# A change to a kernel

A Trainium2 kernel in raw Bass. Each change is traced through the code before it is run; then its result is given, and at the end why.

## The inputs

From the reference program:

~~~python
D_MODEL = 1024
BATCH = 1
SEQ = 256
DEPTH = 2
HEAD_DIM = 64
MEM_DIM = D_MODEL // 4
MEM_HEADS = MEM_DIM // HEAD_DIM
MEM_LEN = 256
FOX_DIM = D_MODEL - MEM_DIM
FOX_HEADS = FOX_DIM // HEAD_DIM
CONV_DIM = D_MODEL - MEM_DIM
CONV_WIDTH = 31
Q_BLOCK = 128
D_FF = ((8 * D_MODEL // 3 + 127) // 128) * 128
N_EXPERTS = 8
TOP_K = 2
EXPERT_FF = 7 * D_MODEL // 2
EXPERT_BLOCK = 128
N_FOX = (DEPTH + 1) // 2
N_CONV = DEPTH // 2
EPS = 1e-6
NEG_INF = -1e30
DEPTH_2 = 1
CHUNK = 64
N_DIFF_HEADS = 4
N_SB_HEADS = 8
DIFF_WIDTH = N_DIFF_HEADS * 2 * HEAD_DIM
SB_WIDTH = N_SB_HEADS * HEAD_DIM
MIX_WIDTH = DIFF_WIDTH + SB_WIDTH
IN_WIDTH = 3 * MIX_WIDTH
D_FF_2 = 4 * D_MODEL
ROPE_THETA = 10000.0
NORM_EPS = 1e-6
N_MOD = 6
_drawn_inputs = setup_inputs
def setup_inputs(seed=0):
    out = dict(first_inputs(seed))
    for name, value in second_inputs(seed + 1).items():
        if name != "x":
            out[name + "_2"] = value
    return out
def setup_inputs(seed=0):
    import zlib
    import numpy as np
    out = dict(_drawn_inputs(seed))
    spreads = {}
    factors = {'norm_mix': 3.631,
     'norm_mem': 8.0,
     'g_mq': 8.0,
     'g_mk': 8.0,
     'fox_g_q': 8.0,
     'fox_g_k': 7.895,
     'conv_b_in': 3.987,
     'conv_dw_b': 3.052,
     'conv_ln_g': 4.541,
     'conv_ln_b': 5.178,
     'ada_b_2': 3.416,
     'mix_norm_g_2': 8.0,
     'lambda_q1_2': 8.0,
     'lambda_k1_2': 8.0,
     'lambda_k2_2': 8.0,
     'diff_subln_g_2': 158.892,
     'ffn_norm_g_2': 18.603,
     'final_norm_g_2': 23.795}
    for name, (base, spread) in spreads.items():
        noise = np.random.default_rng([zlib.crc32(name.encode()), seed]).standard_normal(out[name].shape)
        drawn = base * np.exp(spread * noise) if base else spread * noise
        out[name] = __import__('jax').numpy.asarray(drawn.astype(out[name].dtype))
    for name, factor in factors.items():
        out[name] = (out[name] * factor).astype(out[name].dtype)
    return out
~~~

## The kernel

This version passes the check below. Parts that the changes do not touch are left out, as marked.

~~~python
from contextlib import ExitStack
import numpy as np
import concourse.bass as bass
from concourse import mybir
F32 = mybir.dt.float32
F32R = mybir.dt.float32r
I32 = mybir.dt.int32
U32 = mybir.dt.uint32
ALU = mybir.AluOpType
ACT = mybir.ActivationFunctionType
AX_X = mybir.AxisListType.X
P = 128
D = 1024
KT = D // P
T = 256
TT = T // P
# ... lines 17 to 21 left out
CONV = 768
CT = CONV // P
TAPS = 31
PAD = TAPS - 1
# ... lines 26 to 30 left out
E = 8
EFF = 3584
EFT = EFF // P
CAP = 128
EXTRA = 3
MAXBLK = E + EXTRA
# ... lines 37 to 44 left out
C_ID, C_HEAD, C_ONES = 0, P, 2 * P
C_EPS = 3 * P
C_ROT = C_EPS + 1
# ... lines 48 to 110 left out
def with_modulation(order):
    out, n = [], 0
    for name in order:
        out.append(name)
        if name[0] == "d" and n < ADA_UNITS:
            per = 3 if int(name[1:]) % 3 == 0 else 2
# ... lines 117 to 126 left out
UNITS = UNITS_A + UNITS_B
NUMBER = {name: n for n, name in enumerate(UNITS)}
SPLIT = [name for name in UNITS if not name.startswith("ada")]
POS = {name: p for p, name in enumerate(SPLIT)}
QK_UNITS = ["mk0", "mq0", "fq0", "fq1", "fq2", "fk0", "fk1", "fk2", "mk1", "mq1"]
U0 = len(UNITS_A)
POS0 = len([name for name in UNITS_A if name in POS])
# ... lines 134 to 140 stand in the diff
        self.fills, self.drains, self.at = [0] * 8, [0] * 8, {}
    def add(self, name, bank, own_signal=False, own_drain=False):
        assert name not in self.at, name
        self.at[name] = (bank, self.fills[bank] + 1, self.drains[bank])
        if not own_drain:
            self.drains[bank] += 1
        if not own_signal:
            self.fills[bank] += 1
def build(nc, x_dram, mem_dram, c_dram, cst_dram, cols_dram, main_dram, moe_dram, out):
    ctx = ExitStack()
    with ctx:
        def sb(name, shape, dt=F32):
            return ctx.enter_context(nc.sbuf_tensor(name, shape, dt))
        sems = {}
        def sem(name):
            if name not in sems:
                sems[name] = ctx.enter_context(nc.semaphore(name))
            return sems[name]
# ... lines 159 to 165 left out
        hT = sb("hT", [P, KT, T])
        big = sb("big", [P, 8192])
# ... lines 168 to 176 left out
        nmx = sb("nmx", [P, 3, TT])
        ssum = sb("ssum", [P, 3, TT])
        rsum = sb("rsum", [P, 3, TT])
        gq8 = sb("gq8", [P, 3])
        mod = sb("mod", [P, 48])
        gs = sb("gs", [P, 2, KT])
        lam = sb("lam", [P, 8])
        mx8 = sb("mx8", [P, TT, 8])
        ix8 = sb("ix8", [P, TT, 8], U32)
        lg = sb("lg", [P, TT, E])
# ... lines 187 to 192 stand in the diff
        pexp = sb("pexp", [P, 32])
        etab = sb("etab", [1, 16], I32)
        nbt = sb("nbt", [1, 2], I32)
        warm_out = sb("warm_out", [P, 12])
        def cc(at, n=P):
            return cst[:, at:at + n]
        ident, headones, ones, rot = cc(C_ID), cc(C_HEAD), cc(C_ONES), cc(C_ROT)
# ... lines 200 to 202 left out
        def view(at, a, b, base=None):
            return (big if base is None else base)[:, at:at + a * b].rearrange("p (a b) -> p a b", a=a)
# ... lines 205 to 207 left out
        mem0 = view(0, KT, T)
        x_sq = big[:, 6144:8192]
        upad = view(0, CT, PAD + T)
        cacc = view(1792, CT, T)
        abuf = view(3328, CT, T)
        mem1 = view(3328, KT, T)
        q1 = view(4864, 2, T)
        mkz1 = view(5376, MEM_HEADS, T)
        mv1 = view(6400, TT, MEM)
        c_row = big[:, 6400:6400 + D]
# ... lines 218 to 223 stand in the diff
        scat_b = big[:, 5632:5632 + T]
        sb_l = view(2048, 4, 3 * P)
        normed = view(0, KT, T, sqz)
        selh = sqz[:, 0:FOX_HEADS * P].rearrange("p (h m) -> p h m", h=FOX_HEADS)
        negc = sqz[:, FOX_HEADS * P:FOX_HEADS * P + T]
        xgh = flat(xh)[:, 0:KT * CAP].rearrange("p (a b) -> p a b", a=KT)
        xgl = flat(xl)[:, 0:KT * CAP].rearrange("p (a b) -> p a b", a=KT)
        sg = att_p
        sb_b = view(0, 4, 3 * P, sqz)
# ... lines 233 to 235 left out
        sb_a = att_flat[:, 768:1536].rearrange("p (a b) -> p a b", a=2)
        def pair_of(t, j):
            return t[:, 2 * j:2 * j + 2, :].rearrange("p a b -> p (a b)")
# ... lines 239 to 244 stand in the diff
        S.add("nsum0", 6)
        product("mk0", 0)
# ... lines 247 to 263 left out
        def add_maps(kinds):
            first = len(maps)
# ... lines 266 to 321 left out
        for j in range(4):
            S.add(f"ztok{j}", j)
        S.add("mcum", 5)
        S.add("krow", 4)
        for j in range(2):
            S.add(f"gather{j}", MOE_BANK[f"G{j}"][0], own_drain=True)
# ... lines 328 to 334 stand in the diff
        for j, name in enumerate(WIN):
            product(name, (1 + j) % 4)
# ... lines 337 to 364 left out
        def bank(name):
            return ps[:, S.at[name][0], :]
# ... lines 367 to 370 left out
        def wait_filled(eng, name):
            b, k, _ = S.at[name]
            eng.wait_ge(sem(f"filled{b}"), k)
        def wait_drained(eng, name):
            b, _, k = S.at[name]
            eng.wait_ge(sem(f"drained{b}"), k + 1)
# ... lines 377 to 382 left out
        def wait_done(eng, name, nb=None):
            eng.wait_ge(sem("unit_done"), past_moe(POS[name] + 1, nb))
        def wait_loaded(eng, n, nb=None):
# ... lines 386 to 404 left out
        def _(sp):
            def load(n, nb=None):
                if n >= RAW:
                    before = UNITS[n - RAW]
                    if before not in POS:
                        sp.wait_ge(sem("ada_done"), int(before[3:]) + 1)
                    elif n >= U0 + RAW or n < U0:
                        sp.wait_ge(sem("lo_ready"), past_moe(POS[before] + 1, nb))
                    else:
                        sp.wait_ge(sem("lo_ready"), past_moe(POS0 + n - U0 - RAW + 1, nb))
                src = main_dram[n:n + 1, :, :].rearrange("a p f -> p (a f)")
                sp.dma_start(raw[:, n % RAW, :], src).then_inc(sem(f"ring_loaded{n % RAW}"), 16)
            def load_expert(j, e):
                s = (U0 + j) % RAW
                src = moe_dram[e, j:j + 1, :, :].rearrange("a b p f -> p (a b f)")
                sp.dma_start(raw[:, s, :], src).then_inc(sem(f"ring_loaded{s}"), 16)
            load(0)
            sp.dma_start(flat(mem0), mem_dram).then_inc(sem("ld_mem"), 16)
            sp.dma_start(cst[:, 0:C_ROT], cst_dram[:, 0:C_ROT]).then_inc(sem("ld_cst"), 16)
            sp.dma_start(cols[:, :], cols_dram).then_inc(sem("ld_cols"), 16)
# ... lines 425 to 435 stand in the diff
            with sp.Fori(0, last) as i:
                e = sp.value_load(etab[0:1, bass.ds(i + 1, 1)], min_val=0, max_val=E - 1)
# ... lines 438 to 443 stand in the diff
                k = KT // 2 * half
                wait_raw(sp, "final", k + KT // 2 - 1)
                sp.dma_start(out[:, T * k:T * (k + KT // 2)],
                             sqz[:, T * k:T * (k + KT // 2)]).then_inc(sem("stored"), 16)
            sp.wait_ge(sem("stored"), 32)
        @block.gpsimd
        def _(pool):
            def zero_keys(keys, name):
                pool.memset(keys[:, :, :], 0.0).then_inc(sem(name), 1)
            def subtract_hi(name, src=normed):
                for k in range(POOL_TILES[name]):
                    wait_hi(pool, name, k)
                    pool.tensor_tensor(xl[:, k, :], src[:, k, :], xh[:, k, :].bitcast(F32),
                                       ALU.subtract).then_inc(sem("norm_lo_pool"), 1)
# ... lines 458 to 463 left out
            def normalise(rng):
                for a in rng:
                    w0, w1 = (P, 3 * P) if maps[a]["kind"] != "mem" else (T, 2 * T)
# ... lines 467 to 471 left out
            normalise(fox_maps)
            pool.wait_ge(sem("att_pv"), len(fox_maps))
# ... lines 474 to 480 stand in the diff
                pool.tensor_tensor(al[:, c % 2, :], sg[:, c % 2, :], ah[:, c % 2, :].bitcast(F32),
                                   ALU.subtract).then_inc(sem("hid_lo"), 1)
# ... lines 483 to 485 left out
                if name == f"u{FF0_CH - 1}":
                    subtract_hi("mem1")
# ... lines 488 to 495 stand in the diff
            normalise(diff_maps)
            sbm = cc(C_SBM)
# ... lines 498 to 511 left out
        def _(act):
            step = [0]
            def link(ins):
                step[0] += 1
                ins.then_inc(sem("act_step"), 1)
                act.wait_ge(sem("act_step"), step[0])
# ... lines 518 to 534 left out
            def square(src, dst, j):
                act.activation(dst[:, 512 * j:512 * j + 512], pair_of(src, j), ACT.Square).then_inc(sem("norm_sq"), 1)
# ... lines 537 to 747 left out
            for j in range(4):
                wait_filled(act, f"ztok{j}")
                act.activation(z_tok[:, j // 2, 512 * (j % 2):512 * (j % 2) + 512], bank(f"ztok{j}"),
                               ACT.Copy).then_inc(drained(f"ztok{j}"), 1)
            act.wait_ge(sem("gate_diff"), 1)
            act.activation(pexp[:, 0:2], pexp[:, 0:2], ACT.Exp).then_inc(sem("gate_exp"), 1)
            for j in range(2):
                wait_filled(act, f"gather{j}")
                act.activation(four_of(xgh, j), bank(f"gather{j}"), ACT.Copy).then_inc(sem("gather_hi"), 1)
            act.wait_ge(sem("moe_plan"), 2)
            nb = act.value_load(nbt[0:1, 0:1], min_val=E, max_val=MAXBLK)
            with act.Fori(0, nb) as i:
# ... lines 760 to 764 left out
                def turned_hi(c):
                    b, per, use = MOE_BANK[f"T{c}"]
                    act.wait_ge(sem(f"moe_filled{b}"), i * per + use + 1)
                    act.activation(ah[:, c % 2, :], ps[:, b, :], ACT.Copy).then_inc(sem("moe_hid_hi"), 1)
                for j, (kind, c, half) in enumerate(MOE_ORDER):
                    if kind == "g" and half == 1:
                        act.wait_ge(sem("unit_done"), i * MOE_UNITS + POS0 + j + 1)
                        act.activation(sg[:, c % 2, :], ps[:, 2 * (c % 2), :], ACT.Silu).then_inc(sem("moe_silu"), 1)
                    split_next(j)
                    if kind == "g" and half == 1 and c >= 1:
                        turned_hi(c - 1)
                    if (kind, c, half) == ("d", MOE_CH - 2, 1):
                        turned_hi(MOE_CH - 1)
                        for g in range(2):
# ... lines 779 to 784 stand in the diff
            warm(ACT.Sqrt)
            for j in range(4):
                wait_drained(act, f"scat{j}")
                square(hT, sqz, j)
# ... lines 789 to 799 left out
            for j in range(2):
                wait_done(act, f"sq{j}", nb)
                act.activation(pair_of(qT, 2 + j), bank(f"sq{j}"), ACT.Copy, scale=SCALE).then_inc(drained(f"sq{j}"), 1)
# ... lines 803 to 820 left out
            for j in range(2):
                for g in range(2):
                    wait_drained(act, f"pv{diff_maps[0] // 2 + 2 * j + g}")
                act.activation(att_pT[:, j, :], pair_of(qT, j), ACT.Square).then_inc(sem("sub_sq"), 1)
# ... lines 825 to 867 left out
        def _(pe):
            mm = nc.tensor.matmul
# ... lines 870 to 891 left out
            def head_sum(k):
                pe.wait_ge(sem("qk_sq"), k + 1)
                claim(pe, f"qsum{k}")
                mm(bank(f"qsum{k}"), headones, att_pT[:, k % 2, :], start=True, stop=True).then_inc(filled(f"qsum{k}"), 1)
# ... lines 896 to 925 left out
            def down(name, acc, c, last, count, nb=None):
# ... lines 927 to 930 left out
                pe.wait_ge(sem("hid_lo"), count)
# ... lines 932 to 944 left out
            mm(bank("lam")[:, 0:2], ones, lam[:, 0:2], start=True, stop=True).then_inc(filled("lam"), 1)
# ... lines 946 to 970 left out
            def attention(rng, meanwhile=None):
                n, a0 = len(rng), rng[0]
                for i in range(n + PV_LAG):
# ... lines 974 to 991 left out
                    if 0 <= i - PV_LAG < n:
# ... lines 993 to 1000 left out
                        last = m["kind"] != "diff" or a % 2 == 1
                        mm(o[:, 0:T], m["v"][0], pT[:, 0:T], start=not second, stop=False, skip_group_check=True)
                        if m["kind"] == "mem":
                            ins = mm(o[:, 0:T], m["v"][1], pT[:, T:2 * T], start=False, stop=last,
                                     skip_group_check=True)
                        else:
                            ins = mm(o[:, P:T], m["v"][1], pT[:, T:T + P], start=False, stop=last,
                                     skip_group_check=True)
# ... lines 1009 to 1052 left out
            for c in range(CT):
                if c < CT_PE:
                    wait_drained(pe, f"conv{c}")
                else:
                    pe.wait_ge(sem("conv_tap"), DVE_TAPS - CT + c + 1)
# ... lines 1058 to 1066 left out
            for j in range(4):
                by_channels(f"co{j}", ready=(lambda k: pe.wait_ge(sem("conv_lo"), min(k + 1, CT))) if j == 0 else None)
# ... lines 1069 to 1079 left out
            mm(b[:, 0:E], tri, M[0], start=True, stop=True)
            mm(b[:, E:2 * E], ones, M[0], start=True, stop=False)
            mm(b[:, E:2 * E], tri, M[1], start=False, stop=True)
            mm(b[:, 2 * E:3 * E], ones, M[0], start=True, stop=False)
            mm(b[:, 2 * E:3 * E], ones, M[1], start=False, stop=True).then_inc(filled("mcum"), 1)
            by_token(3)
            def as_rows(name, src):
                claim(pe, name)
                for a in range(2):
                    for t in range(TT):
# ... lines 1090 to 1097 stand in the diff
                        ins = mm(psum[:, CAP * c:CAP * c + CAP], z_tok[:, t, P * (4 * j + c):P * (4 * j + c) + P],
                                 sel[:, t, :], start=(t == 0), stop=(t == TT - 1))
                return ins
            for j in range(4):
                wait_drained(pe, f"ztok{j}")
            pe.wait_ge(sem("moe_sel"), TT)
# ... lines 1104 to 1117 stand in the diff
            with pe.Fori(0, nb) as i:
                def unit(j, k):
                    p = POS0 + j
                    pe.wait_ge(sem("lo_ready"), i * MOE_UNITS + p + 1)
                    return [w[:, p % SPL, :].rearrange("p (k n) -> p k n", k=k) for w in (wh, wl)]
                def spare(use):
                    b, per, at = MOE_BANK[use]
                    pe.wait_ge(sem(f"moe_drained{b}"), i * per + at + 1)
                    return ps[:, b, :], sem(f"moe_filled{b}")
                def spare_drained(use):
                    b, per, at = MOE_BANK[use]
                    pe.wait_ge(sem(f"moe_drained{b}"), i * per + at + 2)
                def turned(c):
                    pe.wait_ge(sem("moe_prod"), i * MOE_CH + c + 1)
                    psum, done = spare(f"T{c}")
# ... lines 1133 to 1141 stand in the diff
                        pe.wait_ge(sem(f"moe_drained{b}"), i * len(MOE_USES[b]) + 1)
                    if kind in "gu":
                        b = 2 * (c % 2) + (kind == "u")
                        w = unit(j, 4)
                        for k in range(4):
                            x = [t[:, 4 * half + k, :] for t in (xgh, xgl)]
                            ins = exact(ps[:, b, :], x, (w[0][:, k, :], w[1][:, k, :]), half == 0 and k == 0,
                                        half == 1 and k == 3)
                    else:
                        w = unit(j, 2)
                        if half == 0:
                            spare_drained(f"T{c}")
                            if c == 0:
                                pe.wait_ge(sem("moe_y"), i * 2 + 1)
                                for b in (4, 5):
                                    pe.wait_ge(sem(f"drained{b}"), before_moe[b])
                        for k in range(2):
                            s = slice(P * (2 * half + k), P * (2 * half + k) + P)
                            for o in range(2):
                                n = slice(512 * o, 512 * o + 512)
                                ins = exact(ps[:, 4 + o, :], (ah[:, c % 2, s], al[:, c % 2, s]),
                                            (w[0][:, k, n], w[1][:, k, n]), c == 0 and half == 0 and k == 0,
                                            c == MOE_CH - 1 and half == 1 and k == 1)
# ... lines 1165 to 1187 stand in the diff
                if name[1] == "v":
                    by_tokens(name, nb)
                else:
                    by_channels(name, nb, arriving("mix2") if j == 0 else None)
                if 1 <= j <= 4:
                    wait_drained(pe, ROPED[j - 1])
                    claim(pe, f"rot{j - 1}")
                    mm(bank(f"rot{j - 1}"), rot, att_pT[:, (j - 1) % 2, :], start=True,
# ... lines 1196 to 1200 left out
            def sb_scores(i):
# ... lines 1202 to 1204 left out
                mm(s[:, T:T + P], k[:, P:T], q[:, P:T], start=True, stop=True).then_inc(filled(f"sbs{i}"), 1)
            for i in (*pair(0), *pair(1)):
                sb_scores(i)
            for j in range(2):
                pe.wait_ge(sem("sub_sq"), j + 1)
                claim(pe, f"sub{j}")
                mm(bank(f"sub{j}"), ones, att_pT[:, j, :], start=True, stop=True).then_inc(filled(f"sub{j}"), 1)
            for g in range(SB_PAIRS + 1):
                for i in pair(g):
# ... lines 1214 to 1218 left out
                    mm(x[:, T:T + P], sufx, m[:, T:T + P], start=True, stop=True,
                       skip_group_check=True).then_inc(filled(f"sbx{i}"), 1)
                for i in pair(g + 2):
                    sb_scores(i)
                for i in pair(g - 1):
# ... lines 1224 to 1229 left out
                    mm(o[:, P:T], v[1], sb_a[:, i % 2, T:T + P], start=False, stop=True,
                       skip_group_check=True).then_inc(sem("sb_pv"), 1)
# ... lines 1232 to 1245 left out
        def _(dve):
            V = nc.vector
            step = [0]
            def link(ins):
                step[0] += 1
                ins.then_inc(sem("dve_step"), 1)
                dve.wait_ge(sem("dve_step"), step[0])
            def stt(out_, in0, scalar, in1, op0, op1):
                return V.scalar_tensor_tensor(out=out_, in0=in0, scalar=scalar, in1=in1, op0=op0, op1=op1)
# ... lines 1255 to 1285 left out
            def norm_shifted(name, gain, scale, at):
                for k in range(KT + 2):
# ... lines 1288 to 1290 left out
                    if k >= 2:
                        t = k - 2
                        wait_hi(dve, name, t)
                        stt(xl[:, t, :], normed[:, t, :], mod[:, at + t:at + t + 1], xh[:, t, :].bitcast(F32), ALU.add,
                            ALU.subtract).then_inc(sem("norm_lo_dve"), 1)
# ... lines 1296 to 1336 left out
            stt(lsf[:, 0, :, :], lsf[:, 0, :, :], 0.0, lsf[:, 1, :, :], ALU.min,
                ALU.subtract).then_inc(sem("fox_logf"), 1)
            split_after("mq0")
            for j in range(6):
                split_after(UNITS_A[3 + j])
                if j == 0:
                    qk_scale("mq0", [(qT[:, 6:8, :], 0, P, gq8[:, 1:2])])
                    wait_lo(dve, "x")
                    V.tensor_copy(selh, ident[:, 0:FOX_HEADS].unsqueeze(2).broadcast_to([P, FOX_HEADS, P])).then_inc(
# ... lines 1346 to 1406 left out
            def residual(name, j):
                h2 = pair_of(hT, j)
                V.tensor_tensor(h2, h2, bank(name), ALU.add).then_inc(drained(name), 1)
# ... lines 1410 to 1419 left out
            def modulation(j):
# ... lines 1421 to 1425 left out
                for o in range(2):
                    ins = V.scalar_tensor_tensor(out=w[:, o, :], in0=w[:, o, :], scalar=1.0, in1=c_row, op0=ALU.mult,
# ... lines 1428 to 1451 left out
            stt(gs[:, 0, :], mod[:, 8:16], 1.0, gains(V_MIX2), ALU.add, ALU.mult)
            stt(gs[:, 1, :], mod[:, 32:40], 1.0, gains(V_FFN2), ALU.add, ALU.mult).then_inc(sem("gs_ready"), 1)
            wait_drained(dve, "lam")
            link(V.tensor_tensor(lam[:, 5:6], lam[:, 3:4], lam[:, 2:3], ALU.subtract))
            link(V.tensor_scalar(lam[:, 6:7], lam[:, 5:6], LAMBDA_INIT, None, ALU.subtract))
            link(V.tensor_scalar(lam[:, 7:8], col(V_SUB), 1.0 - LAMBDA_INIT, None, ALU.mult))
            split_after("mk1")
            norm_lo("mix1")
            split_after("mv1")
            dve.wait_ge(sem("keys1_zeroed"), 1)
# ... lines 1462 to 1467 stand in the diff
                    V.tensor_tensor(upad[:, 2 * j - 6:2 * j - 4, PAD:PAD + T], abuf[:, 2 * j - 6:2 * j - 4, :],
                                    cacc[:, 2 * j - 6:2 * j - 4, :], ALU.mult).then_inc(sem("glu"), 1)
# ... lines 1470 to 1473 left out
            def convolve(first, last):
                for n in range(first, last):
                    tap, c = n // (CT - CT_PE), CT_PE + n % (CT - CT_PE)
# ... lines 1477 to 1480 left out
                    else:
                        dve.wait_ge(sem("conv_tap"), n - (CT - CT_PE) + 1)
# ... lines 1483 to 1493 left out
            for c in range(CT):
                V.tensor_tensor(cacc[:, c, :], cacc[:, c, :], rn[:, :], ALU.subtract).then_inc(sem("ln_centred"), 1)
# ... lines 1496 to 1524 left out
            marks = plan_f[:, 0, :]
            V.tensor_tensor(marks, oh[:, 0, :, :].rearrange("p a b -> p (a b)"),
                            oh[:, 1, :, :].rearrange("p a b -> p (a b)"), ALU.add).then_inc(sem("moe_marks"), 1)
            V.tensor_tensor(pexp[:, 0:2].unsqueeze(2), mx8[:, :, 1:2], mx8[:, :, 0:1],
                            ALU.subtract).then_inc(sem("gate_diff"), 1)
# ... lines 1530 to 1533 left out
            V.tensor_copy(plan_f[:, 2, 0:E], bank("mcum")[:, 2 * E:3 * E]).then_inc(drained("mcum"), 1)
# ... lines 1535 to 1547 left out
            link(V.tensor_tensor(two(9), two(8), plan_f[:, 7, 0:E].unsqueeze(1).broadcast_to([P, TT, E]), ALU.mult))
            link(V.tensor_tensor(plan_f[:, 10, :], plan_f[:, 9, :], pos, ALU.add))
            link(V.tensor_scalar(plan_f[:, 11, 0:E], ei, float(CAP), None, ALU.mult))
            link(V.tensor_tensor(two(12), two(10), plan_f[:, 11, 0:E].unsqueeze(1).broadcast_to([P, TT, E]), ALU.add))
            for a in range(2):
                r = plan_f[:, 13 + a, :].rearrange("p (a b) -> p a b", a=TT)
                link(V.tensor_tensor(r, oh[:, a, :, :], two(12), ALU.mult))
                ins = V.tensor_reduce(kcol[:, a, :], r, AX_X, ALU.add)
                if a == 0:
# ... lines 1557 to 1579 stand in the diff
            link(V.tensor_scalar(pexp[0:1, 16:16 + EXTRA], pexp[0:1, 16:16 + EXTRA], float(E - 1), None, ALU.min))
            V.tensor_copy(etab[0:1, 0:E], cst[0:1, C_EI:C_EI + E])
            V.tensor_copy(etab[0:1, E:E + EXTRA], pexp[0:1, 16:16 + EXTRA]).then_inc(sem("moe_plan"), 1)
            V.tensor_copy(nbt[0:1, 0:1], pexp[0:1, 8:9])
            V.tensor_scalar(nbt[0:1, 1:2], pexp[0:1, 8:9], -1.0, None, ALU.add).then_inc(sem("moe_plan"), 1)
            dve.wait_ge(sem("gate_exp"), 1)
            link(V.tensor_scalar(pexp[:, 2:4], pexp[:, 0:2], 1.0, None, ALU.add))
# ... lines 1587 to 1592 stand in the diff
                dve.wait_ge(sem("gather_hi"), j + 1)
                rest(four_of(xgl, j), bank(f"gather{j}"),
                     four_of(xgh, j)).then_inc(sem(f"moe_drained{MOE_BANK[f'G{j}'][0]}"), 1)
            wait_filled(dve, "grow")
            V.tensor_copy(krow[:, 2:4, :].rearrange("p a b -> p (a b)"), bank("grow")).then_inc(drained("grow"), 1)
# ... lines 1598 to 1604 stand in the diff
                def split_next(j):
                    n, p = U0 + j + SPL, POS0 + j + SPL
                    dve.wait_ge(sem("hi_ready"), i * MOE_UNITS + p + 1)
                    rest(wl[:, p % SPL, :], raw[:, n % RAW, :], wh[:, p % SPL, :]).then_inc(sem("lo_ready"), 1)
                def turned_lo(c):
# ... lines 1610 to 1620 stand in the diff
                        dve.wait_ge(sem("moe_silu"), i * MOE_CH + c + 1)
                        V.tensor_tensor(sg[:, c % 2, :], sg[:, c % 2, :], ps[:, 2 * (c % 2) + 1, :],
                                        ALU.mult).then_inc(sem("moe_prod"), 1)
# ... lines 1624 to 1642 stand in the diff
                            b = MOE_BANK[f"G{g}"][0]
                            dve.wait_ge(sem("gather_hi"), i * 2 + 2 + g + 1)
                            rest(four_of(xgl, g), ps[:, b, :], four_of(xgh, g)).then_inc(sem(f"moe_drained{b}"), 1)
            for j in range(4):
                wait_filled(dve, f"scat{j}")
                residual(f"scat{j}", j)
# ... lines 1649 to 1697 left out
            for g in range(SB_PAIRS):
# ... lines 1699 to 1704 left out
                for i in pair(g):
                    if i >= 4:
                        dve.wait_ge(sem("sb_exp"), i - 3)
                    stt(sb_b[:, i % 4, :], bank(f"sbs{i}")[:, 0:3 * P], 0.0, sb_l[:, i % 4, :], ALU.min,
                        ALU.subtract).then_inc(drained(f"sbs{i}"), 1)
# ... lines 1710 to 1712 left out
                stt(qT[:, g, :], qT[:, g, :], lam[:, 7:8], r, ALU.mult, ALU.mult).then_inc(sem("sub_out"), 1)
                for i in pair(g):
                    wait_filled(dve, f"sbx{i}")
                    wait_drained(dve, f"sbs{i}")
                    V.tensor_tensor(sb_b[:, i % 4, :], sb_b[:, i % 4, :], bank(f"sbx{i}")[:, 0:3 * P],
                                    ALU.subtract).then_inc(drained(f"sbx{i}"), 1)
# ... lines 1719 to 1764 left out
def main_units(A):
    fox, kv, win = A["fox_w_in"][0], A["w_mem_kv"], A["w_in_2"][0]
    by_name = {}
    def put(prefixes, units):
        per = len(units) // len(prefixes)
# ... lines 1770 to 1792 left out
    for j, (kind, c, half) in enumerate(MOE_ORDER):
# ... lines 1794 to 1806 left out
    for at, name in ((V_MIX, "norm_mix"), (V_MEM, "norm_mem"), (V_FFN, "norm_ffn"), (V_CB, "conv_b_in"),
                     (V_DWB, "conv_dw_b"), (V_LNG, "conv_ln_g"), (V_LNB, "conv_ln_b"), (V_MIX2, "mix_norm_g_2"),
                     (V_FFN2, "ffn_norm_g_2"), (V_FIN2, "final_norm_g_2"), (V_SUB, "diff_subln_g_2"),
                     (V_ADA, "ada_b_2"), (V_TAP, "conv_dw")):
        put(at, A[name])
    for at, name in ((V_FGQ, "fox_g_q"), (V_FGK, "fox_g_k"), (V_GMQ, "g_mq"), (V_GMK, "g_mk")):
# ... lines 1813 to 1832 left out
        drams.append(nc.dram_tensor(name, a.shape, F32, kind="ExternalInput").ap())
# ... lines 1834 to 1838 left out
~~~

## The check

Each version is built for the chip and then run in the instruction-level simulator with its race detector on. The run must end, and the outputs must be finite and agree with the reference within bounds. A version can fail by a data race, a semaphore race, a deadlock, NaN or inf, wrong values, a read of memory that it has not written, or a refusal by the build. The simulator fills memory that was never written with NaN and refuses most reads of bytes that still belong to an earlier tile.

## Change 1, to the kernel above

~~~diff
--- before.py
+++ after.py
@@ -134,7 +134,7 @@
 MOE_ORDER = [(name[0], int(name[1:]), half) for name in ffn_order(MOE_CH, ("g", "u"), "d") for half in range(2)]
 MOE_UNITS = len(MOE_ORDER)
 assert MOE_UNITS % RAW == 0 and MOE_UNITS % SPL == 0
-MOE_USES = {6: ["T0", "S2", "T2", "T4", "T6", "G1"], 7: ["S0", "S1", "T1", "S3", "T3", "T5", "G0"]}
+MOE_USES = {6: ["T0", "T2", "T4", "T6", "G1"], 7: ["T1", "T3", "T5", "G0"]}
 MOE_BANK = {use: (b, len(uses), j) for b, uses in MOE_USES.items() for j, use in enumerate(uses)}
 class Sessions:
     def __init__(self):
@@ -187,6 +187,12 @@
         ixf = sb("ixf", [P, TT, 2])
         oh = sb("oh", [P, 2, TT, E])
         plan_f = sb("plan_f", [P, 16, 16])
+        kidx = sb("kidx", [P, 2, TT], U32)
+        yidx = sb("yidx", [P, 2, TT], U32)
+        kept = sb("kept", [P, 2, TT])
+        gkept = sb("gkept", [P, 2, TT])
+        kfl = sb("kfl", [P, 2, TT])
+        marks = sb("marks", [P, 4])
         lt8 = sb("lt8", [P, E, E])
         kcol = sb("kcol", [P, 2, TT])
         gcol = sb("gcol", [P, 2, TT])
@@ -218,6 +224,11 @@
         diag = view(6912, DIAG_RING, P)
         z_tok = view(0, TT, D)
         y_tok = big[:, 2048:3072]
+        x_blk = big[:, 3072:4096]
+        zeros = big[:, 0:D]
+        upad_flat = big[:, 0:CT * (PAD + T)]
+        y_got = [view(0, TT, D), view(5888, TT, D)]
+        y_kept = y_got[0]
         krow = view(4096, 4, T)
         sel = view(5120, TT, CAP)
         scat = big[:, 5376:5376 + T]
@@ -239,6 +250,10 @@
         def four_of(t, j):
             return t[:, 4 * j:4 * j + 4, :].rearrange("p a b -> p (a b)")
         ps = ctx.enter_context(nc.psum_tensor("ps", [P, 8, 512], F32))
+        x_rows = nc.dram_tensor("x_rows", (MAXBLK + 1, P, D), F32).ap()
+        y_rows = nc.dram_tensor("y_rows", (MAXBLK + 1, P, D), F32).ap()
+        x_by_row = x_rows.rearrange("a p f -> (a p) f")
+        y_by_row = y_rows.rearrange("a p f -> (a p) f")
         S = Sessions()
         def product(name, b):
             S.add(name, b, own_signal=True)
@@ -328,7 +343,7 @@
         S.add("grow", 5)
         before_moe = list(S.drains)
         for j in range(4):
-            S.add(f"scat{j}", 4 + j)
+            S.add(f"scat{j}", (6, 7, 4, 5)[j])
         S.add("nsum5", 0)
         ROPED = ("dq0", "dq1", "dk0", "dk1")
         WIN = UNITS_B[:12]
@@ -425,11 +440,20 @@
             sp.dma_start(flat(hT), x_dram).then_inc(sem("ld_x"), 16)
             for n in range(1, U0):
                 load(n)
+                if n == NUMBER["u2"]:
+                    sp.wait_ge(sem("upad_zeroed"), 1)
+                    sp.dma_start(x_rows.rearrange("a p f -> p a f"),
+                                 zeros.unsqueeze(1).broadcast_to([P, MAXBLK + 1, D])).then_inc(sem("rows_zeroed"), 16)
+                    sp.dma_start(y_rows[E - 1:MAXBLK + 1, :, :].rearrange("a p f -> p a f"),
+                                 zeros.unsqueeze(1).broadcast_to([P, MAXBLK + 2 - E, D])).then_inc(sem("rows_zeroed"), 16)
                 if n == 2:
                     sp.dma_start(cst[:, C_ROT:C_END], cst_dram[:, C_ROT:C_END]).then_inc(sem("ld_cst_rest"), 16)
             for j in range(MOE_UNITS):
                 sp.wait_ge(sem("lo_ready"), POS0 + j - RAW + 1)
                 load_expert(j, slice(0, 1))
+                if j == 20:
+                    sp.wait_ge(sem("x_scattered"), 16 * 2 * TT)
+                    sp.dma_start(x_blk, x_rows[1:2, :, :].rearrange("a p f -> p (a f)")).then_inc(sem("x_loaded"), 16)
             sp.wait_ge(sem("moe_plan"), 2)
             nb = sp.value_load(nbt[0:1, 0:1], min_val=E, max_val=MAXBLK)
             last = sp.value_load(nbt[0:1, 1:2], min_val=E - 1, max_val=MAXBLK - 1)
@@ -438,6 +462,15 @@
                 for j in range(MOE_UNITS):
                     sp.wait_ge(sem("lo_ready"), i * MOE_UNITS + POS0 + MOE_UNITS + j - RAW + 1)
                     load_expert(j, bass.ds(e, 1))
+                    if j == 12:
+                        sp.wait_ge(sem("moe_y"), i * 2 + 3)
+                        sp.dma_start(y_rows[bass.ds(i, 1), :, :].rearrange("a p f -> p (a f)"),
+                                     y_tok).then_inc(sem("y_stored"), 16)
+                    if j == 20:
+                        b, per, use = MOE_BANK["G1"]
+                        sp.wait_ge(sem(f"moe_filled{b}"), i * per + use + 1)
+                        sp.dma_start(x_blk, x_rows[bass.ds(i + 2, 1), :, :].rearrange("a p f -> p (a f)")).then_inc(
+                            sem("x_loaded"), 16)
             for n in range(U0, len(UNITS)):
                 load(n, nb)
             for half in range(2):
@@ -474,7 +507,7 @@
             pool.dma_start(big[:, 3328:3328 + KT * T], mem_dram).then_inc(sem("ld_mem1"), 16)
             pool.dma_start(c_row, c_dram.broadcast_to([P, D])).then_inc(sem("ld_c"), 16)
             zero_keys(mkz1, "keys1_zeroed")
-            pool.memset(upad[:, :, 0:PAD], 0.0).then_inc(sem("upad_zeroed"), 1)
+            pool.memset(upad_flat, 0.0).then_inc(sem("upad_zeroed"), 1)
             subtract_hi("ffn0")
             def hidden_lo(c, count):
                 pool.wait_ge(sem("hid_hi"), count)
@@ -488,8 +521,37 @@
             subtract_hi("mix1")
             normalise(mem_maps)
             wait_done(pool, "co3")
-            pool.memset(y_tok, 0.0).then_inc(sem("moe_y"), 1)
-            pool.memset(scat, 0.0).then_inc(sem("moe_scat"), 1)
+            pool.memset(y_tok[:, 0:1], 0.0).then_inc(sem("moe_y"), 1)
+            pool.memset(marks[:, 0:1], 0.0).then_inc(sem("y_stored"), 1)
+            for j in range(4):
+                wait_drained(pool, f"ztok{j}")
+            pool.wait_ge(sem("rows_zeroed"), 32)
+            pool.wait_ge(sem("moe_rows"), 1)
+            for a in range(2):
+                for t in range(TT):
+                    pool.indirect_dma_start(x_by_row, bass.IndirectOffsetOnAxis(kidx[:, a, t:t + 1], 0), z_tok[:, t, :],
+                                            None).then_inc(sem("x_scattered"), 16)
+            pool.wait_ge(sem("moe_plan"), 2)
+            last = pool.value_load(nbt[0:1, 1:2], min_val=E - 1, max_val=MAXBLK - 1)
+            pool.wait_ge(sem("x_scattered"), 16 * 2 * TT)
+            pool.wait_ge(sem("moe_kept"), 2)
+            pool.wait_ge(sem("y_stored"), last * 16 + 1)
+            pool.tensor_tensor(marks[:, 2:4], kept[:, 0, :], kept[:, 1, :], ALU.add).then_inc(sem("y_all"), 1)
+            pool.wait_ge(sem("y_all"), 1)
+            for t in range(TT):
+                for a in range(2):
+                    pool.indirect_dma_start(y_got[a][:, t, :], None, y_by_row,
+                                            bass.IndirectOffsetOnAxis(yidx[:, a, t:t + 1], 0)).then_inc(
+                                                sem(f"y_got{t}"), 16)
+            for t in range(TT):
+                pool.wait_ge(sem(f"y_got{t}"), 32)
+                pool.tensor_scalar(y_got[0][:, t, :], y_got[0][:, t, :], gkept[:, 0, t:t + 1], None,
+                                   ALU.mult).then_inc(sem("y_gated"), 1)
+                pool.tensor_scalar(y_got[1][:, t, :], y_got[1][:, t, :], gkept[:, 1, t:t + 1], None,
+                                   ALU.mult).then_inc(sem("y_gated"), 1)
+                pool.wait_ge(sem("y_gated"), 2 * t + 2)
+                pool.tensor_tensor(y_kept[:, t, :], y_got[0][:, t, :], y_got[1][:, t, :],
+                                   ALU.add).then_inc(sem("y_kept"), 1)
             for j in range(4):
                 wait_drained(pool, f"scat{j}")
             zero_keys(kz, "keys_zeroed")
@@ -779,6 +841,7 @@
                             b, per, use = MOE_BANK[f"G{g}"]
                             act.wait_ge(sem(f"moe_filled{b}"), i * per + use + 1)
                             act.activation(four_of(xgh, g), ps[:, b, :], ACT.Copy).then_inc(sem("gather_hi"), 1)
+                act.wait_ge(sem("y_stored"), i * 16 + 1)
                 for g in range(2):
                     act.activation(y_tok[:, 512 * g:512 * g + 512], ps[:, 4 + g, :],
                                    ACT.Copy).then_inc(sem("moe_y"), 1)
@@ -1090,8 +1153,6 @@
                         ins = mm(bank(name)[:, T * a + P * t:T * a + P * t + P],
                                  src[:, a, t:t + 1].broadcast_to([P, P]), ident, start=True, stop=True)
                 ins.then_inc(filled(name), 1)
-            pe.wait_ge(sem("moe_keys"), 1)
-            as_rows("krow", kcol)
             def gather(psum, j):
                 for c in range(4):
                     for t in range(TT):
@@ -1104,14 +1165,23 @@
             for j in range(2):
                 claim(pe, f"gather{j}")
                 gather(bank(f"gather{j}"), j).then_inc(filled(f"gather{j}"), 1)
+            as_rows("krow", kcol)
             pe.wait_ge(sem("moe_plan"), 2)
             nb = pe.value_load(nbt[0:1, 0:1], min_val=E, max_val=MAXBLK)
             pe.wait_ge(sem("moe_gates"), 2)
             as_rows("grow", gcol)
+            def tokens_of_earlier_blocks(psum, j):
+                for c in range(2):
+                    o = 2 * j + c
+                    for t in range(TT):
+                        at = T * c + P * t
+                        mm(psum[:, at:at + P], y_kept[:, t, P * o:P * o + P], ident, start=(c == 0 and t == 0), stop=False,
+                           skip_group_check=True)
             def scatter(psum, j):
                 for c in range(2):
                     o = 2 * j + c
-                    ins = mm(psum[:, T * c:T * c + T], y_tok[:, P * o:P * o + P], scat, start=True, stop=True)
+                    ins = mm(psum[:, T * c:T * c + T], y_tok[:, P * o:P * o + P], scat, start=False, stop=True,
+                             skip_group_check=True)
                 return ins
             for b in (0, 1, 2, 3, 6, 7):
                 pe.wait_ge(sem(f"drained{b}"), before_moe[b])
@@ -1133,9 +1203,12 @@
                     for f in range(4):
                         ins = pe.transpose(psum[:, P * f:P * f + P], sg[:, c % 2, P * f:P * f + P], ident)
                     ins.then_inc(done, 1)
-                def scattered(j):
-                    psum, done = spare(f"S{j}")
-                    scatter(psum, j).then_inc(done, 1)
+                def next_rows(g):
+                    psum, done = spare(f"G{g}")
+                    for f in range(4):
+                        at = 512 * g + P * f
+                        ins = pe.transpose(psum[:, P * f:P * f + P], x_blk[:, at:at + P], ident)
+                    ins.then_inc(done, 1)
                 for j, (kind, c, half) in enumerate(MOE_ORDER):
                     if j < 2:
                         b = MOE_BANK[f"G{half}"][0]
@@ -1165,23 +1238,21 @@
                     ins.then_inc(sem("unit_done"), 1)
                     if (kind, half) == ("g", 1) and c >= 1:
                         turned(c - 1)
-                    if (kind, half) == ("u", 1) and c < 4:
-                        if c == 0:
-                            pe.wait_ge(sem("moe_y"), i * 2 + 1)
-                            pe.wait_ge(sem("moe_scat"), i + 1)
-                        scattered(c)
                     if (kind, c, half) == ("d", MOE_CH - 2, 1):
                         turned(MOE_CH - 1)
-                        pe.wait_ge(sem("moe_sel"), i * TT + 2 * TT)
+                        pe.wait_ge(sem("x_loaded"), i * 16 + 16)
                         for g in range(2):
-                            psum, done = spare(f"G{g}")
-                            gather(psum, g).then_inc(done, 1)
-            pe.wait_ge(sem("moe_y"), nb * 2 + 1)
-            pe.wait_ge(sem("moe_scat"), nb + 1)
+                            next_rows(g)
             for b in (6, 7):
                 pe.wait_ge(sem(f"moe_drained{b}"), nb * len(MOE_USES[b]) + 1)
-            for j in range(4):
+            pe.wait_ge(sem("y_kept"), TT)
+            for j in range(4):
+                if j == 2:
+                    pe.wait_ge(sem("moe_y"), nb * 2 + 1)
                 claim(pe, f"scat{j}")
+                tokens_of_earlier_blocks(bank(f"scat{j}"), j)
+            pe.wait_ge(sem("moe_scat"), 1)
+            for j in range(4):
                 scatter(bank(f"scat{j}"), j).then_inc(filled(f"scat{j}"), 1)
             norm_sum(5)
             for j, name in enumerate(WIN):
@@ -1462,6 +1533,7 @@
             keys("mk1", mkz1, 0, col(V_GMK + 1))
             split_after("mq1")
             dve.wait_ge(sem("upad_zeroed"), 1)
+            dve.wait_ge(sem("rows_zeroed"), 32)
             for j in range(6):
                 if j >= 3:
                     wait_drained(dve, f"ci{j}")
@@ -1557,23 +1629,17 @@
                     link(ins)
             ins.then_inc(sem("moe_keys"), 1)
             iota = cc(C_IOTA, CAP)
-            def select(count, first=False):
-                if not first:
-                    dve.wait_ge(sem("keys_moved"), count)
-                for t in range(TT):
-                    V.tensor_scalar(sel[:, t, :], iota, kcol[:, 0, t:t + 1], None,
-                                    ALU.is_equal).then_inc(sem("sel_half"), 1)
-                dve.wait_ge(sem("sel_half"), count * TT + TT)
-                for t in range(TT):
-                    stt(sel[:, t, :], iota, kcol[:, 1, t:t + 1], sel[:, t, :], ALU.is_equal,
-                        ALU.add).then_inc(sem("moe_sel"), 1)
-                dve.wait_ge(sem("moe_sel"), count * TT + TT)
-                V.tensor_scalar(kcol[:, :, :], kcol[:, :, :], -float(CAP), None, ALU.add).then_inc(sem("keys_moved"), 1)
             dve.wait_ge(sem("moe_keys"), 1)
-            wait_filled(dve, "krow")
-            select(0, first=True)
-            link(V.tensor_tensor(plan_f[0:1, 15, 0:E], plan_f[0:1, 5, 0:E], plan_f[0:1, 4, 0:E], ALU.add))
-            link(V.tensor_scalar(pexp[0:1, 8:9], plan_f[0:1, 15, E - 1:E], float(E), None, ALU.add))
+            for t in range(TT):
+                V.tensor_scalar(sel[:, t, :], iota, kcol[:, 0, t:t + 1], None,
+                                ALU.is_equal).then_inc(sem("sel_half"), 1)
+            dve.wait_ge(sem("sel_half"), TT)
+            for t in range(TT):
+                stt(sel[:, t, :], iota, kcol[:, 1, t:t + 1], sel[:, t, :], ALU.is_equal,
+                    ALU.add).then_inc(sem("moe_sel"), 1)
+            V.tensor_copy(kidx[:, :, :], kcol[:, :, :]).then_inc(sem("moe_rows"), 1)
+            link(V.tensor_tensor(plan_f[:, 15, 0:E], plan_f[:, 5, 0:E], plan_f[:, 4, 0:E], ALU.add))
+            link(V.tensor_scalar(pexp[:, 8:9], plan_f[:, 15, E - 1:E], float(E), None, ALU.add))
             link(V.tensor_tensor(lt8[0:1, 0:EXTRA, :], plan_f[0:1, 15, 0:E].unsqueeze(1).broadcast_to([1, EXTRA, E]),
                                  cst[0:1, C_XI:C_XI + EXTRA * E].rearrange("p (a b) -> p a b", a=EXTRA), ALU.is_le))
             link(V.tensor_reduce(pexp[0:1, 16:16 + EXTRA], lt8[0:1, 0:EXTRA, :], AX_X, ALU.add))
@@ -1587,6 +1653,11 @@
             V.reciprocal(gcol[:, 0, :], pexp[:, 2:4]).then_inc(sem("moe_gates"), 1)
             dve.wait_ge(sem("moe_gates"), 1)
             V.tensor_tensor(gcol[:, 1, :], gcol[:, 0, :], pexp[:, 0:2], ALU.mult).then_inc(sem("moe_gates"), 1)
+            link(V.tensor_scalar(pexp[:, 9:10], pexp[:, 8:9], -1.0, float(CAP), ALU.add, ALU.mult))
+            link(V.tensor_scalar(kept[:, :, :], kcol[:, :, :], pexp[:, 9:10], None, ALU.is_lt))
+            V.tensor_tensor(gkept[:, :, :], gcol[:, :, :], kept[:, :, :], ALU.mult).then_inc(sem("moe_kept"), 1)
+            link(V.tensor_tensor(kfl[:, :, :], kcol[:, :, :], kept[:, :, :], ALU.mult))
+            V.tensor_copy(yidx[:, :, :], kfl[:, :, :]).then_inc(sem("moe_kept"), 1)
             wait_filled(dve, "krow")
             V.tensor_copy(krow[:, 0:2, :].rearrange("p a b -> p (a b)"), bank("krow")).then_inc(drained("krow"), 1)
             for j in range(2):
@@ -1598,7 +1669,10 @@
             wait_drained(dve, "krow")
             wait_drained(dve, "grow")
             sid = cst[:, C_SID:C_SID + 1]
-            dve.wait_ge(sem("moe_scat"), 1)
+            link(V.tensor_scalar(krow[:, 0:2, :], krow[:, 0:2, :], pexp[:, 9:10], None, ALU.subtract))
+            link(stt(scat, krow[:, 0, :], sid, krow[:, 2, :], ALU.is_equal, ALU.mult))
+            link(stt(scat_b, krow[:, 1, :], sid, krow[:, 3, :], ALU.is_equal, ALU.mult))
+            V.tensor_tensor(scat, scat, scat_b, ALU.add).then_inc(sem("moe_scat"), 1)
             dve.wait_ge(sem("moe_plan"), 2)
             nb = dve.value_load(nbt[0:1, 0:1], min_val=E, max_val=MAXBLK)
             with dve.Fori(0, nb) as i:
@@ -1610,11 +1684,6 @@
                     b = MOE_BANK[f"T{c}"][0]
                     dve.wait_ge(sem("moe_hid_hi"), i * MOE_CH + c + 1)
                     rest(al[:, c % 2, :], ps[:, b, :], ah[:, c % 2, :]).then_inc(sem(f"moe_drained{b}"), 1)
-                def add_tokens(s):
-                    b, per, use = MOE_BANK[f"S{s}"]
-                    dve.wait_ge(sem(f"moe_filled{b}"), i * per + use + 1)
-                    h2 = pair_of(hT, s)
-                    V.tensor_tensor(h2, h2, ps[:, b, :], ALU.add).then_inc(sem(f"moe_drained{b}"), 1)
                 for j, (kind, c, half) in enumerate(MOE_ORDER):
                     if (kind, half) == ("u", 1):
                         dve.wait_ge(sem("unit_done"), i * MOE_UNITS + POS0 + j + 1)
@@ -1624,19 +1693,6 @@
                     split_next(j)
                     if (kind, half) == ("g", 1) and c >= 1:
                         turned_lo(c - 1)
-                    if (kind, half) == ("u", 1) and c < 4:
-                        add_tokens(c)
-                    if (kind, c, half) == ("g", 3, 0):
-                        select(i + 1)
-                    if (kind, c, half) == ("g", 4, 0):
-                        stt(scat, krow[:, 0, :], sid, krow[:, 2, :], ALU.is_equal, ALU.mult).then_inc(sem("scat_half"), 1)
-                        stt(scat_b, krow[:, 1, :], sid, krow[:, 3, :], ALU.is_equal,
-                            ALU.mult).then_inc(sem("scat_half"), 1)
-                        dve.wait_ge(sem("scat_half"), i * 3 + 2)
-                        V.tensor_scalar(krow[:, 0:2, :], krow[:, 0:2, :], -float(CAP), None,
-                                        ALU.add).then_inc(sem("scat_half"), 1)
-                        dve.wait_ge(sem("scat_half"), i * 3 + 3)
-                        V.tensor_tensor(scat, scat, scat_b, ALU.add).then_inc(sem("moe_scat"), 1)
                     if (kind, c, half) == ("d", MOE_CH - 2, 1):
                         turned_lo(MOE_CH - 1)
                         for g in range(2):
~~~

### Trace

1. Hunks in order.
   - `MOE_USES`: the S uses go; bank 6 has T0, T2, T4, T6, G1 and bank 7 has T1, T3, T5, G0.
   - New small tiles: `kidx`, `yidx`, `kept`, `gkept`, `kfl`, `marks`. New views of `big`: `x_blk`, `zeros`, `upad_flat`, `y_got`, `y_kept`.
   - DRAM `x_rows`, `y_rows`, 12 blocks of 128 rows each.
   - `scat0..3` move to banks 6, 7, 4, 5.
   - SP: zero fills (`rows_zeroed`), `x_blk` loads (`x_loaded`), `y_tok` stores (`y_stored`).
   - Pool: full `upad` memset, four scatters, four gathers, gating into `y_kept`.
   - ACT: a wait on `y_stored`.
   - PE: `krow` later, `next_rows`, and a two-part sum at the end.
   - DVE: a wait on `rows_zeroed`; `select` once; index and gate tables; `scat` built once; in-loop adds gone.

2. Spare banks. The first gathers raise `moe_drained6` and `moe_drained7` to 1. In trip 0, T0 waits 1, T2 2, T4 3, T6 4, G1 5; each drain adds one. Bank 7 gives T1 1, T3 2, T5 3, G0 4. Trip 1 starts at 6 and 5, which equal `i*5+1` and `i*4+1`. The tail waits `nb*5+1` and `nb*4+1`. The order T6, G0, G1 at `d5` agrees with the lists.

3. Views of `big`. `z_tok` and `y_got[0]` hold 0:2048, `y_tok` 2048:3072, `x_blk` 3072:4096, `krow` 4096:5120, `sel` to 5376, `scat` to 5632, `scat_b` to 5888, `y_got[1]` 5888:7936. Only `z_tok` and `y_got[0]` overlap. The scatters read `z_tok`, and Pool waits `x_scattered` 64 (4 × 16) before gathering. PE's first gather also reads `z_tok`, but the `y_stored` wait depends on whole trips that come after it. `c_row` and `diag` belong to earlier steps, which are finished by then.

4. Zero fill. `zeros` is columns 0:1024 of the 1716 that `upad_flat` clears. SP waits `upad_zeroed`, and DVE waits `rows_zeroed` 32 before writing `upad`. Can SP's stall after loading `u2` starve Pool? Pool needs the fox attention before that memset, whose units precede `u2`; they are already issued. The memset newly touches `mem0` columns up to 1716, tile 6 included. The old one already touched tiles 0 to 5 at this point, after fox attention, while `mem0` fed the first memory keys; tile 6's reader has finished by then. The y fill is blocks 7..11, five blocks, and the source broadcast count `MAXBLK + 2 - E` is 5.

5. x rows. `kidx` is the key 128·block + position, as the old minus `CAP` per block implies. Pool waits `moe_rows`, the four drains and the fill. Indices are unique within a scatter. Prologue load j=20 waits 64 and brings block 1. SP trip i brings block i+2 after `moe_filled6` reaches i·5+5; the G1 transposes follow G0's on PE, so both reads of `x_blk` are past. PE waits i·16+16: 16 at trip 0, and nb·16 at the last. Loads total 1 + (nb−1) = nb. The highest block is nb ≤ 11, inside 12.

6. Transposes. g=0 takes columns 0..511 into four feature tiles, matching `four_of(xgh, 0)`; g=1 takes the rest. Empty slots are zeros from the fill, as the selection matmul gave.

7. y stores. Pool makes `moe_y` 1 and `y_stored` 1. ACT trip 0 waits 1, writes, and `moe_y` is 3. SP trip 0 waits 3, stores block 0, and `y_stored` is 17. ACT trip 1 waits 17. The last ACT trip waits (nb−1)·16+1, and SP makes nb−1 stores. Is mixing a Pool increment with DMA increments a semaphore race? The DMA can only be issued after ACT has seen 1 and written, so value 1 has one source, and each 16 must be complete before the next store. The Trainium skill's DMA page advises a dedicated semaphore that is 0 at first DMA use; here it is 1. The total is still unambiguous, so values cannot be mistaken, though a builder check on this is not visible.

8. Cycle test. SP at j=12 waits for block i's output while loading block i+1; block i's units were issued in the trip before. At j=20 it waits for G1 of trip i, already implied. ACT trip i+1's write of `y_tok` needs store i, which SP reaches without it. Pool's long `y_stored` wait blocks nothing in the loop, since DVE makes `turned_lo`. It closes without a cycle.

9. DVE tables. `pexp[:, 8:9]` is now computed on all partitions from `plan_f` 4 and 5; their writing lines are left out, though row 7 is consumed on all partitions. `pexp` 9 is (nb−1)·128. `gkept` reads `gcol[:, 1]`, whose write is followed by two `link`ed instructions; ScalarE and VectorE queues are strict FIFO by the Trainium skill's PSUM page, and the intervening instructions are waited upon. `kfl` is linked before `yidx`. Pool waits `moe_kept` 2. In the DVE function, `marks = plan_f[:, 0, :]` is a local name, so Pool's tile is untouched.

10. Gathers. A kept key is below (nb−1)·128, hence in stored blocks; the rest read row 0 with gate 0, a finite product. Even a view of the whole `y_rows` is written: blocks 0..6 by stores (nb ≥ 8), 7..11 by the fill. Each `y_got{t}` waits 32. `y_gated` waits are 2 and 4 before the in-place adds, and `y_kept` ends at 2.

11. krow. The move leaves PE ordered by `moe_sel`, which follows `moe_keys`. DVE no longer waits for `krow` before selecting, and `kcol` no longer changes, so no write meets that read. DVE copies, subtracts the last block's base, then links `scat` and `scat_b`; `moe_scat` 1 follows. The dropped memset of `scat` is covered, since `scat` is fully written and DVE follows PE's `krow`.

12. Final sum. Banks 6 and 7 are free after the `moe_drained` waits; banks 4 and 5 wait `moe_y` nb·2+1 at j=2, before their claim. In each bank only c=0, t=0 has `start`, clearing the bank's bits; the other three 128-column pieces overwrite. The scatter then finds all 512 columns set and adds. The product `y_kept`ᵀ · identity gives features by tokens, which `residual` adds to `hT` with `bank(name)`. Bank counts stay one fill and drain each over 4..7.

13. Weighing. Nothing traced yields a fault. The riskiest new access is the reuse of `y_tok` between ACT and the store, closed by `act.wait_ge(sem("y_stored"), i * 16 + 1)`. What remains is how the detector sees four scatters into one DRAM tensor and the mixed semaphore; their rows are disjoint and the totals exact. The forecast is a pass.

Verdict before the run: it passes the check (chance of passing: 73 in 100).

### Result

The version passed the check. It also gave the right result on a Trainium2 chip.

## Why change 1 passed

A near version failed with a data race:

~~~text
RaceCondition: Single-core race (core 0)
WRITE(kfl) without proper synchronization with prior op WRITE(kfl) which is Pool instruction #92, but this WRITE is only synchronized with Pool instructions through #90.
Prior Instruction I-1064 :  PL Memset out=[dt.float32@kfl_set:[[4, 128], [1, 2]]] mode=Const constant=0  update:S[y_stored]++1
Current Instruction I-11301 : DVE TensorTensor out=[dt.float32@kfl_set:[[4, 128], [1, 4]]] in=[dt.float32@kcol_set:[[4, 128], [1, 4]], dt.float32@kept_set:[[4, 128], [1, 4]]] op=AluOpType.mult  update:S[dve_step]++1
~~~

From that version to this one:

~~~diff
--- before.py
+++ after.py
@@ -193,4 +193,5 @@
         gkept = sb("gkept", [P, 2, TT])
         kfl = sb("kfl", [P, 2, TT])
+        marks = sb("marks", [P, 4])
         lt8 = sb("lt8", [P, E, E])
         kcol = sb("kcol", [P, 2, TT])
@@ -443,7 +444,7 @@
                     sp.wait_ge(sem("upad_zeroed"), 1)
                     sp.dma_start(x_rows.rearrange("a p f -> p a f"),
-                                 zeros.unsqueeze(1).broadcast_to([P, MAXBLK + 1, D])).then_inc(sem("x_rows_zeroed"), 16)
+                                 zeros.unsqueeze(1).broadcast_to([P, MAXBLK + 1, D])).then_inc(sem("rows_zeroed"), 16)
                     sp.dma_start(y_rows[E - 1:MAXBLK + 1, :, :].rearrange("a p f -> p a f"),
-                                 zeros.unsqueeze(1).broadcast_to([P, MAXBLK + 2 - E, D])).then_inc(sem("y_rows_zeroed"), 16)
+                                 zeros.unsqueeze(1).broadcast_to([P, MAXBLK + 2 - E, D])).then_inc(sem("rows_zeroed"), 16)
                 if n == 2:
                     sp.dma_start(cst[:, C_ROT:C_END], cst_dram[:, C_ROT:C_END]).then_inc(sem("ld_cst_rest"), 16)
@@ -522,8 +523,8 @@
             wait_done(pool, "co3")
             pool.memset(y_tok[:, 0:1], 0.0).then_inc(sem("moe_y"), 1)
-            pool.memset(kfl[:, 0, :], 0.0).then_inc(sem("y_stored"), 1)
+            pool.memset(marks[:, 0:1], 0.0).then_inc(sem("y_stored"), 1)
             for j in range(4):
                 wait_drained(pool, f"ztok{j}")
-            pool.wait_ge(sem("x_rows_zeroed"), 16)
+            pool.wait_ge(sem("rows_zeroed"), 32)
             pool.wait_ge(sem("moe_rows"), 1)
             for a in range(2):
@@ -536,5 +537,5 @@
             pool.wait_ge(sem("moe_kept"), 2)
             pool.wait_ge(sem("y_stored"), last * 16 + 1)
-            pool.tensor_tensor(kfl[:, 0, :], kept[:, 0, :], kept[:, 1, :], ALU.add).then_inc(sem("y_all"), 1)
+            pool.tensor_tensor(marks[:, 2:4], kept[:, 0, :], kept[:, 1, :], ALU.add).then_inc(sem("y_all"), 1)
             pool.wait_ge(sem("y_all"), 1)
             for t in range(TT):
@@ -1533,5 +1534,5 @@
             split_after("mq1")
             dve.wait_ge(sem("upad_zeroed"), 1)
-            dve.wait_ge(sem("x_rows_zeroed"), 16)
+            dve.wait_ge(sem("rows_zeroed"), 32)
             for j in range(6):
                 if j >= 3:
~~~

The place most easily broken is the seed of `y_stored`. ACT's first `act.wait_ge(sem("y_stored"), i * 16 + 1)` needs a count of 1 before any store, so Pool issues a small memset only to raise it. That memset still writes bytes, and nothing printed makes DVE wait for it before DVE computes its tables.

The near version aimed it at `kfl[:, 0, :]`. DVE later writes all of `kfl` in `link(V.tensor_tensor(kfl[:, :, :], ...))`. The message names exactly this pair, Pool Memset I-1064 and DVE TensorTensor I-11301, with DVE synchronized only through Pool #90 while the memset is #92.

This version writes `marks[:, 0:1]`, which DVE never touches: its own `marks` is the local name for `plan_f[:, 0, :]`. The other signal writes `marks[:, 2:4]`. Its near form also wrote `kfl`, but after `pool.wait_ge(sem("moe_kept"), 2)`, which follows DVE's read of `kfl`; that pair was ordered.

The diff also merges the two fill semaphores. In the near version no line waited for `y_rows_zeroed`; the wait for `rows_zeroed` at 32 covers both fills.

The deciding rule, two engines' writes to the same bytes need a synchronizing chain, is the message's; the overview skill page also calls such unsynced access a real hazard. The near version on a chip: not run. A late memset there could zero half of `kfl` before `yidx` is made.

The trace in hindsight. Step 7 came nearest: it traced the `y_stored` count from 1 through 17 to (nb−1)·16+1, correctly, but not where the seeding memset writes, which is the near version's fault. Step 9 supplies half of the reason, that DVE's `marks` is a local name and "Pool's tile is untouched", without asking what else Pool's two signal writes could have hit.

The pass settles step 7's and step 13's doubt about a semaphore mixing a Pool increment with DMA increments, and step 13's about four scatters into one DRAM tensor, for the build and the simulator's detector; the chip's right result is separate evidence.

Step 4 (what has finished before the `upad` memset) and step 9 (`plan_f` rows 4 and 5 on all partitions) rest on left-out lines.

To carry over. When an instruction is added only to raise a semaphore, check the bytes it writes as well as its count: every other engine's access to those bytes needs a wait that orders it, and off PE the same engine's later ones a wait or an explicit drain, or nothing else may touch those bytes.
